# DeltaNet head pipeline: convolution edge bias folded into the ScalarE tap, and the GpSimd weight-split order rearranged

A Trainium2 kernel in raw Bass, reviewed for correctness before it was run.

## The reference

~~~python
import math
import jax, jax.numpy as jnp
from jax import lax
import numpy as np
D_MODEL = 1024
BATCH = 1
SEQ = 256
DEPTH = 2
GRID_W = 64
CTX_LEN = 256
N_HEADS = 16
N_KV_HEADS = 4
HEAD_DIM = 64
GROUP = N_HEADS // N_KV_HEADS
ROPE_THETA = 10000.0
Q_BLOCK = 128
CONV_WIDTH = 3
SC_WIDTH = D_MODEL
DN_HEADS = 8
DN_DIM = 128
DN_CHUNK = 64
D_FF = 2816
N_BRANCH = 3
N_SUB = 3
EPS = 1e-6
ATT_Q = N_HEADS * HEAD_DIM
ATT_KV = N_KV_HEADS * HEAD_DIM
DN_W = DN_HEADS * DN_DIM
BRANCH_W = ATT_Q
SPLIT_SIZES = (ATT_Q, ATT_KV, ATT_KV, SC_WIDTH, SC_WIDTH, SC_WIDTH, 3 * DN_W, DN_W, DN_HEADS, DN_HEADS, DN_HEADS, DN_HEADS, N_BRANCH * D_MODEL)
D_IN_PROJ = ATT_Q + 2 * ATT_KV + 3 * SC_WIDTH + 4 * DN_W + 4 * DN_HEADS + N_BRANCH * D_MODEL
kernel_name = 'hybrid_dit_gqa_shortconv_gdn_macaron'
def _rmsnorm(x, g):
    xf = x.astype(jnp.float32)
    y = xf * lax.rsqrt(jnp.mean(xf * xf, axis=-1, keepdims=True) + EPS)
    return (y * g.astype(jnp.float32)).astype(x.dtype)
def _l2norm(x):
    return x * lax.rsqrt(jnp.sum(x * x, axis=-1, keepdims=True) + EPS)
def _adaln(cond, w, b):
    return (jax.nn.silu(cond) @ w + b).reshape(cond.shape[0], 3 * N_SUB, D_MODEL)
def _modulate(x, g, mod, j):
    return _rmsnorm(x, g) * (1 + mod[:, 3 * j + 1, None]) + mod[:, 3 * j, None]
def _ffn_half(h, mod, j, g, w1, w3, w2):
    u = _modulate(h, g, mod, j)
    return h + 0.5 * mod[:, 3 * j + 2, None] * ((jax.nn.silu(u @ w1) * (u @ w3)) @ w2)
def _split_cols(z):
    return jnp.split(z, [int(s) for s in np.cumsum(SPLIT_SIZES)[:-1]], axis=-1)
def _dwconv(x, w):
    p = w.shape[0] // 2
    return lax.conv_general_dilated(x, w[:, None, :].astype(x.dtype), window_strides=(1,), padding=[(p, p)],
                                    dimension_numbers=('NWC', 'WIO', 'NWC'), feature_group_count=x.shape[-1])
def _rope_2d(rows):
    row = jnp.repeat(jnp.arange(rows, dtype=jnp.float32), GRID_W)
    col = jnp.tile(jnp.arange(GRID_W, dtype=jnp.float32), rows)
    n_freq = HEAD_DIM // 4
    inv = ROPE_THETA ** (-jnp.arange(n_freq, dtype=jnp.float32) / n_freq)
    ang = jnp.concatenate([row[:, None] * inv, col[:, None] * inv], axis=-1)
    return jnp.cos(ang), jnp.sin(ang)
def _apply_rope(x, cos, sin):
    c = cos[None, :, None, :].astype(x.dtype)
    s = sin[None, :, None, :].astype(x.dtype)
    x1, x2 = jnp.split(x, 2, axis=-1)
    return jnp.concatenate([x1 * c - x2 * s, x1 * s + x2 * c], axis=-1)
def _att_qkv(p, q_norm_g, k_norm_g):
    B, T = p[0].shape[:2]
    q = _rmsnorm(p[0].reshape(B, T, N_HEADS, HEAD_DIM), q_norm_g)
    k = _rmsnorm(p[1].reshape(B, T, N_KV_HEADS, HEAD_DIM), k_norm_g)
    v = p[2].reshape(B, T, N_KV_HEADS, HEAD_DIM)
    return q, k, v
def _group(q):
    B, T = q.shape[:2]
    return q.reshape(B, T, N_KV_HEADS, GROUP, HEAD_DIM)
def _attend(q, k, v):
    s = jnp.einsum('bqhgd,bkhd->bhgqk', q * HEAD_DIM ** -0.5, k).astype(jnp.float32)
    p = jax.nn.softmax(s, axis=-1).astype(v.dtype)
    return jnp.einsum('bhgqk,bkhd->bqhgd', p, v)
def _attention_blocked(q, k, v):
    B, T = q.shape[:2]
    nb = T // Q_BLOCK
    qb = jnp.moveaxis(_group(q).reshape(B, nb, Q_BLOCK, N_KV_HEADS, GROUP, HEAD_DIM), 1, 0)
    ob = lax.map(lambda qi: _attend(qi, k, v), qb)
    return jnp.moveaxis(ob, 0, 1).reshape(B, T, ATT_Q)
def _short_conv(p, w):
    return p[3] * _dwconv(p[4] * p[5], w)
def _gated_delta_chunked(q, k, v, g, beta, s0):
    B, T, H, Dk = q.shape
    Dv = v.shape[-1]
    nc = T // DN_CHUNK
    def chunks(t):
        t = t.reshape((B, nc, DN_CHUNK, H) + t.shape[3:])
        return jnp.moveaxis(t, (1, 3), (0, 2))
    qc = chunks(q) * Dk ** -0.5
    kc, vc, bc = chunks(k), chunks(v), chunks(beta)
    gc = jnp.cumsum(chunks(g), axis=-1)
    idx = jnp.arange(DN_CHUNK)
    incl = idx[:, None] >= idx[None, :]
    strict = idx[:, None] > idx[None, :]
    diff = gc[..., :, None] - gc[..., None, :]
    decay_mat = jnp.where(incl, jnp.exp(jnp.where(incl, diff, 0.0)), 0.0)
    kb = kc * bc[..., None]
    a_mat = jnp.where(strict, jnp.einsum('nbhid,nbhjd->nbhij', kb, kc) * decay_mat, 0.0)
    rhs = jnp.concatenate([vc * bc[..., None], kb * jnp.exp(gc)[..., None]], axis=-1)
    sol = lax.linalg.triangular_solve(a_mat, rhs, left_side=True, lower=True, unit_diagonal=True)
    u, w = sol[..., :Dv], sol[..., Dv:]
    attn_intra = jnp.einsum('nbhid,nbhjd->nbhij', qc, kc) * decay_mat
    def step(s, inp):
        q_i, k_i, u_i, w_i, g_i, a_i = inp
        v_new = u_i - jnp.einsum('bhcd,bhde->bhce', w_i, s)
        o = jnp.einsum('bhcd,bhde->bhce', q_i * jnp.exp(g_i)[..., None], s) + jnp.einsum('bhij,bhje->bhie', a_i, v_new)
        g_last = g_i[..., -1:]
        s = s * jnp.exp(g_last)[..., None] + jnp.einsum('bhcd,bhce->bhde', k_i * jnp.exp(g_last - g_i)[..., None], v_new)
        return s, o
    s_fin, o = lax.scan(step, s0, (qc, kc, u, w, gc, attn_intra))
    return jnp.moveaxis(o, (0, 2), (1, 3)).reshape(B, T, H, Dv), s_fin
def _dn_inputs(p, dn_conv):
    y = jax.nn.silu(_dwconv(p[6], dn_conv)).astype(jnp.float32)
    B, T = y.shape[:2]
    q, k, v = [t.reshape(B, T, DN_HEADS, DN_DIM) for t in jnp.split(y, 3, axis=-1)]
    return (_l2norm(q), _l2norm(k), v) + tuple(t.astype(jnp.float32) for t in p[8:12])
def _dn_bidirectional(pl, pc, dn_a_log, dn_dt_bias):
    B = pl[0].shape[0]
    o_lat, o_ctx = None, None
    for d in range(2):
        def prep(p):
            g = -jnp.exp(dn_a_log[d].astype(jnp.float32)) * jax.nn.softplus(p[3 + d] + dn_dt_bias[d].astype(jnp.float32))
            beta = jax.nn.sigmoid(p[5 + d])
            ins = (p[0], p[1], p[2], g, beta)
            return tuple(jnp.flip(t, axis=1) for t in ins) if d == 1 else ins
        s0 = jnp.zeros((B, DN_HEADS, DN_DIM, DN_DIM), jnp.float32)
        oc, sc = _gated_delta_chunked(*prep(pc), s0)
        ol, _ = _gated_delta_chunked(*prep(pl), sc)
        if d == 1:
            oc, ol = jnp.flip(oc, axis=1), jnp.flip(ol, axis=1)
        o_lat = ol if o_lat is None else o_lat + ol
        o_ctx = oc if o_ctx is None else o_ctx + oc
    return o_lat, o_ctx
def _dn_output(o, gate, g):
    B, T = o.shape[:2]
    y = _rmsnorm(o, g) * jax.nn.silu(gate.astype(jnp.float32).reshape(B, T, DN_HEADS, DN_DIM))
    return y.reshape(B, T, DN_W).astype(gate.dtype)
def _merge(att, conv, dn, gz, w_br, w_out):
    gates = jax.nn.sigmoid(gz)
    m = (gates[..., :D_MODEL] * (att @ w_br[0])
         + gates[..., D_MODEL:2 * D_MODEL] * (conv @ w_br[1])
         + gates[..., 2 * D_MODEL:] * (dn @ w_br[2]))
    return m @ w_out
def _token_mixer(u, uc, cos, sin, w_in, b_in, q_norm_g, k_norm_g, sc_conv, dn_conv, dn_a_log, dn_dt_bias,
                 dn_norm_g, w_br, w_out, with_ctx_out):
    pl = _split_cols(u @ w_in + b_in)
    pc = _split_cols(uc @ w_in + b_in)
    ql, kl, vl = _att_qkv(pl, q_norm_g, k_norm_g)
    qc, kc, vc = _att_qkv(pc, q_norm_g, k_norm_g)
    ql, kl = _apply_rope(ql, cos, sin), _apply_rope(kl, cos, sin)
    k_all = jnp.concatenate([kc, kl], axis=1)
    v_all = jnp.concatenate([vc, vl], axis=1)
    att_l = _attention_blocked(ql, k_all, v_all)
    conv_l = _short_conv(pl, sc_conv)
    dn_l, dn_c = _dn_bidirectional(_dn_inputs(pl, dn_conv), _dn_inputs(pc, dn_conv), dn_a_log, dn_dt_bias)
    out_l = _merge(att_l, conv_l, _dn_output(dn_l, pl[7], dn_norm_g), pl[12], w_br, w_out)
    if not with_ctx_out:
        return out_l, None
    B, Lc = uc.shape[:2]
    att_c = _attend(_group(qc), kc, vc).reshape(B, Lc, ATT_Q)
    conv_c = _short_conv(pc, sc_conv)
    out_c = _merge(att_c, conv_c, _dn_output(dn_c, pc[7], dn_norm_g), pc[12], w_br, w_out)
    return out_l, out_c
def setup_inputs(seed: int = 0) -> dict:
    key = jax.random.key(seed)
    ks = jax.random.split(key, 24)
    f32 = jnp.float32
    D = D_MODEL
    def nrm(k, shape, scale):
        return jax.random.normal(k, shape, f32) * scale
    dt = jnp.exp(jax.random.uniform(ks[17], (DEPTH, 2, DN_HEADS), f32, math.log(1e-3), math.log(1e-1)))
    return {
        'x': nrm(ks[0], (BATCH, SEQ, D), 1.0),
        'c': nrm(ks[1], (BATCH, D), 1.0),
        'ctx': nrm(ks[2], (BATCH, CTX_LEN, D), 1.0),
        'c_ctx': nrm(ks[3], (D,), 1.0),
        'w_ada': nrm(ks[4], (DEPTH, D, 3 * N_SUB * D), 0.5 * D ** -0.5),
        'b_ada': nrm(ks[5], (DEPTH, 3 * N_SUB * D), 0.02),
        'norm_g': 1.0 + nrm(ks[6], (DEPTH, N_SUB, D), 0.05),
        'ffn_w1': nrm(ks[7], (DEPTH, 2, D, D_FF), D ** -0.5),
        'ffn_w3': nrm(ks[8], (DEPTH, 2, D, D_FF), D ** -0.5),
        'ffn_w2': nrm(ks[9], (DEPTH, 2, D_FF, D), D_FF ** -0.5),
        'w_in': nrm(ks[10], (DEPTH, D, D_IN_PROJ), D ** -0.5),
        'b_in': nrm(ks[11], (DEPTH, D_IN_PROJ), 0.02),
        'q_norm_g': 1.0 + nrm(ks[12], (DEPTH, HEAD_DIM), 0.05),
        'k_norm_g': 1.0 + nrm(ks[13], (DEPTH, HEAD_DIM), 0.05),
        'sc_conv': nrm(ks[14], (DEPTH, CONV_WIDTH, SC_WIDTH), CONV_WIDTH ** -0.5),
        'dn_conv': nrm(ks[15], (DEPTH, CONV_WIDTH, 3 * DN_W), CONV_WIDTH ** -0.5),
        'dn_a_log': jnp.log(jax.random.uniform(ks[16], (DEPTH, 2, DN_HEADS), f32, 1.0, 16.0)),
        'dn_dt_bias': dt + jnp.log(-jnp.expm1(-dt)),
        'dn_norm_g': 1.0 + nrm(ks[18], (DEPTH, DN_DIM), 0.05),
        'w_br': nrm(ks[19], (DEPTH, N_BRANCH, BRANCH_W, D), BRANCH_W ** -0.5),
        'w_out': nrm(ks[20], (DEPTH, D, D), D ** -0.5),
        'final_norm_g': 1.0 + nrm(ks[21], (D,), 0.05),
    }
def reference(x, c, ctx, c_ctx, w_ada, b_ada, norm_g, ffn_w1, ffn_w3, ffn_w2, w_in, b_in, q_norm_g, k_norm_g,
              sc_conv, dn_conv, dn_a_log, dn_dt_bias, dn_norm_g, w_br, w_out, final_norm_g):
    n = x.shape[1]
    rows = n // GRID_W
    cos, sin = _rope_2d(rows)
    h, hc = x, ctx
    c_ctx_b = c_ctx[None]
    for l in range(DEPTH):
        last = l == DEPTH - 1
        ml = _adaln(c, w_ada[l], b_ada[l])
        mc = _adaln(c_ctx_b, w_ada[l], b_ada[l])
        h = _ffn_half(h, ml, 0, norm_g[l, 0], ffn_w1[l, 0], ffn_w3[l, 0], ffn_w2[l, 0])
        hc = _ffn_half(hc, mc, 0, norm_g[l, 0], ffn_w1[l, 0], ffn_w3[l, 0], ffn_w2[l, 0])
        u = _modulate(h, norm_g[l, 1], ml, 1)
        uc = _modulate(hc, norm_g[l, 1], mc, 1)
        o, oc = _token_mixer(u, uc, cos, sin, w_in[l], b_in[l], q_norm_g[l], k_norm_g[l], sc_conv[l], dn_conv[l],
                             dn_a_log[l], dn_dt_bias[l], dn_norm_g[l], w_br[l], w_out[l], not last)
        h = h + ml[:, 5, None] * o
        h = _ffn_half(h, ml, 2, norm_g[l, 2], ffn_w1[l, 1], ffn_w3[l, 1], ffn_w2[l, 1])
        if not last:
            hc = hc + mc[:, 5, None] * oc
            hc = _ffn_half(hc, mc, 2, norm_g[l, 2], ffn_w1[l, 1], ffn_w3[l, 1], ffn_w2[l, 1])
    return _rmsnorm(h, final_norm_g)
_drawn_inputs = setup_inputs
def setup_inputs(seed=0):
    import zlib
    import numpy as np
    out = dict(_drawn_inputs(seed))
    spreads = {}
    factors = {'ctx': 2.742, 'b_in': 4.514, 'q_norm_g': 8.0, 'k_norm_g': 8.0, 'dn_norm_g': 7.252}
    for name, (base, spread) in spreads.items():
        noise = np.random.default_rng([zlib.crc32(name.encode()), seed]).standard_normal(out[name].shape)
        drawn = base * np.exp(spread * noise) if base else spread * noise
        out[name] = __import__('jax').numpy.asarray(drawn.astype(out[name].dtype))
    for name, factor in factors.items():
        out[name] = (out[name] * factor).astype(out[name].dtype)
    return out
~~~

## The kernel before

This version passed the check below.

Parts that the change does not touch are left out, as marked.

~~~python
from contextlib import ExitStack, contextmanager
import numpy as np
import concourse.bass as bass
from concourse import mybir
D = 1024
KT = D // 128
SEQ, CTX = 256, 256
T = CTX + SEQ
TC = T // 128
DEPTH = 2
HD = 64
NH, NKV = 16, 4
DNH = 8
DFF = 2816
FT = DFF // 128
EPS = 1e-6
NEG = -1.0e30
PIECES = (8, 8, 6)
assert sum(PIECES) == FT
OQ, OK, OV = 0, 1024, 1280
O3, O4, O5 = 1536, 2560, 3584
ODN, OG, OAB, OGZ = 4608, 7680, 8704, 8736
D_IN = 11808
V_KV = 0
V_Q = 4
V_QG, V_KG = 12, 13
V_HEAD = 14
HV = 13
V_CONV = V_HEAD + DNH * HV
CV = 6
V_GZ = V_CONV + KT * CV
V_NG = V_GZ + 24
V_DNG = V_NG + 24
NVL = V_DNG + 1
V_FG = 2 * NVL
V_C = V_FG + KT
V_ADA = V_C + 2 * KT
NV = V_ADA + 2 * 72
C_ID, C_OFF, C_ONE, C_SEL = 0, 128, 256, 384
C_FIRST = 388
C_BLK, C_PERM = 388, 516
C_LV = 644
C_NM = C_LV + 7 * 128
C_CUM = C_NM + 256
C_COS, C_SIN = C_CUM + 256, C_CUM + 512
C_S4 = C_CUM + 768
NC = C_S4 + 32
R_AB, R_DT, R_AL = 0, 32, 48
NR = 64
HB_G, HB_GC, HB_NEG, HB_BETA, HB_KD, HB_TOT = range(6)
HBN = 48
MODS = 72
LEADS = 4
# ... lines 54 to 98 left out
def build(nc, stream, h_in, vecs_in, rows_in, wab_in, consts_in, cond_in, gcd, out):
    f32, f32r, f16 = mybir.dt.float32, mybir.dt.float32r, mybir.dt.float16
    ALU, ACT, AX = mybir.AluOpType, mybir.ActivationFunctionType, mybir.AxisListType
    ds = bass.ds
    P = plan()
    NB = P["blocks"]
    ctx = ExitStack()
    with ctx:
        def sb(name, shape, dt=f32):
            return ctx.enter_context(nc.sbuf_tensor(name, shape, dt))
        def sem(name):
            return ctx.enter_context(nc.semaphore(name))
# ... lines 111 to 144 left out
        bank = [ctx.enter_context(nc.psum_tensor(f"bank{i}", [128, 512], f32)) for i in range(8)]
# ... lines 146 to 160 left out
        SM = m[:, 2048:3072]
# ... lines 162 to 183 left out
        DT = m[:, 0:1024].rearrange("p (d t) -> p d t", d=2)
        Qt = m[:, 1024:2048].rearrange("p (d t) -> p d t", d=2)
        eo = Qt
        AT = m[:, 2048:3072].rearrange("p (d t) -> p d t", d=2)
        IT = m[:, 3072:4096].rearrange("p (d t) -> p d t", d=2)
# ... lines 189 to 202 left out
        PT = gcr
# ... lines 204 to 230 left out
        E = {n: sem(n) for n in (
# ... lines 232 to 239 left out
        A = {n: sem(n) for n in (
            "a_x", "a_sq", "a_sum", "a_rstd", "a_norm", "a_swap", "a_done", "a_vx", "a_vturn", "a_vtok",
            "s_sum", "s_max", "s_exp", "s_scaled", "s_turned", "s_pt", "s_pv", "att_hi", "att_low", "gate_raw")}
        C = {n: sem(n) for n in ("c_vec", "c_p4", "c_out", "c_hi", "br_gate", "mh_ready", "mx_ready")}
        out_ready, out_stored = sem("out_ready"), sem("out_stored")
        block = ctx.enter_context(nc.Block())
        class Steps:
            def __init__(self, eng, s):
                self.eng, self.s, self.base, self.k = eng, s, 0, 0
            def do(self, ins):
                ins.then_inc(self.s, 1)
                self.k += 1
            def sync(self):
                self.eng.wait_ge(self.s, self.base + self.k)
            @contextmanager
# ... lines 255 to 282 left out
        FIRST = ([(t, j) for j0 in (0, 2) for t in range(4) for j in (j0, j0 + 1)],
                 [(t, j) for t in range(4, KT) for j in (0, 1)], [(t, 2) for t in range(4, KT)], [(t, 3) for t in range(4, KT)])
        HALF_FIRST = [*((t, j) for t in range(KT) for j in range(3)), *((t, 3) for t in range(KT))]
        OPENING = ((0, 0), (0, 1), (1, 0), (1, 1), (0, 2), (1, 2), (2, 0), (2, 1), (2, 2), (0, 3), (1, 3), (2, 3),
# ... lines 287 to 362 left out
        def _(pool):
# ... lines 364 to 369 left out
            def heads(l):
                c0 = CTX if l == DEPTH - 1 else 0
                def split(B, j):
                    pool.wait_ge(hi_ready, 4 * B + j + 1)
                    pool.wait_ge(lo_ready, 4 * B + j)
                    pool.tensor_tensor(wlo[:, j, :], raw[:, j, :], whi[:, j, :].bitcast(f32), ALU.subtract).then_inc(lo_ready, 1)
                def masked(f):
                    pool.wait_ge(gcr_loaded, 16 * f + 16)
# ... lines 378 to 382 left out
                def low_squares(b, n):
# ... lines 384 to 386 left out
                    pool.tensor_tensor(hsq[:, n, a:T], x[:, a:T], x[:, a:T], ALU.mult).then_inc(E["low_square"], 1)
                    pool.wait_ge(E["low_square"], k - 1)
                    pool.wait_ge(E["hsq_ready"], 2 * f + n + 1)
                    pool.tensor_tensor(square_lo[n][:, a:T], hsq[:, n, a:T], square_hi[n][:, a:T].bitcast(f32),
                                       ALU.subtract).then_inc(E["low_square"], 1)
                def tail(b):
                    o = l * DNH + b
                    pool.wait_ge(E["bh_ready"], o + 1)
                    pool.tensor_tensor(bl[:, ds(b, 1), c0:T].rearrange("p a t -> p (a t)"), gate[:, c0:T],
                                       bh[:, ds(b, 1), c0:T].rearrange("p a t -> p (a t)").bitcast(f32),
                                       ALU.subtract).then_inc(E["head_ready"], 1)
                def step(b, follow, after=True):
                    o = l * DNH + b
                    pool.wait_ge(E["qn_ready"], o + 1)
                    have(pool, E["on_ready"], o)
                    for d in range(2):
                        pool.wait_ge(E["eg_ready"], 2 * o + d + 1)
                        pool.tensor_tensor(Qt[:, d, c0:T], qkv[:, 0, c0:T], eg[:, d, c0:T], ALU.mult).then_inc(E["qt_ready"], 1)
                    if after:
                        tail(b - 1)
                    pool.wait_ge(E["kq_ready"], o + 1)
                    for d in range(2):
                        pool.wait_ge(E["dt_ready"], 2 * o + d + 1)
                        pool.tensor_tensor(IT[:, d, c0:T], KQs[:, c0:T], DT[:, d, c0:T], ALU.mult).then_inc(E["it_ready"], 1)
                    if follow:
                        masked(o + 1)
                        for n in range(2):
                            low_squares(b + 1, n)
                        split(P[("head", l)][0] + b + 2, 1)
                        split(P[("head", l)][0] + b + 2, 2)
                        split(P[("head", l)][0] + b + 3, 0)
                masked(l * DNH)
                step(0, True, False)
                with pool.Fori(1, DNH - 1) as b:
                    step(b, True)
                step(DNH - 1, False)
                tail(DNH - 1)
            for l in range(DEPTH):
                if l:
                    squares(3 * l)
                squares(3 * l + 1)
                heads(l)
                squares(3 * l + 2)
            squares(3 * DEPTH)
        @block.scalar
        def _(act):
            steps = Steps(act, act_step)
            def split(B, j):
                if isinstance(B, int) and B >= NB:
                    return
                act.wait_ge(raw_in[j], 16 * (B + 1))
                if not (isinstance(B, int) and B == 0):
                    act.wait_ge(panel_done, 4 * (B - 1) + j + 1)
                act.activation(whi[:, j, :], raw[:, j, :], ACT.Copy).then_inc(hi_ready, 1)
            def log_exp():
# ... lines 442 to 444 left out
            def log_mean(out_, sums, n):
                steps.do(act.activation(out_, sums, ACT.Ln, scale=1.0 / n, bias=eps[:, 0:1]))
            def rsqrt(out_, sums, n, ready):
                log_mean(out_, sums, n)
                steps.sync()
                act.activation(out_, out_, ACT.Exp, scale=-0.5).then_inc(ready, 1)
            act.sem_inc(ada_row, 1)
            act.wait_ge(setup_loaded, 32)
            act.activation(onesr[:, :], ones, ACT.Copy)
            act.activation(idr[:, :], ident, ACT.Copy)
            act.activation(nidr[:, :], ident, ACT.Copy, scale=-1.0).then_inc(setup_act, 1)
            act.wait_ge(setup_dve, 1)
            act.activation(cstat[:, :, 0:2], vec[:, V_C:V_C + 16].rearrange("p (k c) -> p k c", c=2), ACT.Silu).then_inc(setup_act, 1)
# ... lines 458 to 484 left out
            def half_norm(n, l, j, B, G):
# ... lines 486 to 488 left out
                def high(k):
# ... lines 490 to 492 left out
                    act.activation(uh[:, t, a:b], half_nut[:, k % 8, :], ACT.Identity,
                                   bias=mod[:, sh + t, c:c + 1]).then_inc(uh_ready, 1)
                high(0)
                have(act, pair_done[1], G + 2)
# ... lines 497 to 594 left out
            def load_cond():
                for n in range(2):
                    act.dma_start(cond[n], cond_in[n:n + 1, :].broadcast_to([128, 1024])).then_inc(h_loaded, 16)
            def ab_rows(l):
                act.wait_ge(ab_acc, l + 1)
                act.activation(abT, bank[6][:, :], ACT.Copy).then_inc(ab_flat, 1)
            def ab_rates(l):
                act.wait_ge(ab_z, 2 * l + 1)
                act.activation(SM[:, 128:192], SM[:, 64:128], ACT.Exp)
                act.activation(SM[:, 192:256], SM[:, 960:1024], ACT.Exp, scale=-1.0)
                steps.do(act.activation(SM[:, 256:272], rows[:, l, R_AL:R_AL + 16], ACT.Exp))
                steps.sync()
                act.activation(SM[:, 320:384], SM[:, 128:192], ACT.Ln, bias=1.0).then_inc(ab_exp, 1)
            def ab_decays(l):
                act.wait_ge(ab_z, 2 * l + 2)
                act.activation(SM[:, 640:704], SM[:, 448:512], ACT.Exp)
                act.activation(SM[:, 704:768], SM[:, 512:576], ACT.Exp)
                act.activation(SM[:, 768:832], SM[:, 576:640], ACT.Exp).then_inc(ab_exp, 1)
            def prep_tap(l, b, n):
                s0 = 1 if l == DEPTH - 1 else 0
                j = (1, 0, 2)[n]
                a = s0 if j == 0 else 0
                act.wait_ge(E["hv_ready"], l * DNH + b + 1)
                act.wait_ge(panel_done, 4 * (P[("head", l)][0] + b) + n + 1)
                if j == 0:
                    wait(act, E["qt_ready"], 2 * (l * DNH + b))
                x = kraw[:, :] if j == 1 else qkv[:, j, :]
                act.activation(x[:, a * CTX:T], bank[n][:, a * CTX:T], ACT.Identity, scale=hv[:, 5 + 3 * j:6 + 3 * j],
                               bias=hx[:, 9 + j:10 + j]).then_inc(E["tap_ready"], 1)
            def load_rows(l, b):
                wait(act, E["qt_ready"], 2 * (l * DNH + b))
                act.dma_start(gcr[:, :, :].rearrange("p d t -> p (d t)"),
                              gcd[ds(l * DNH + b, 1), :].broadcast_to([128, 1024])).then_inc(gcr_loaded, 16)
            def prep_silu(l, b, n, first=False):
                c0 = CTX if l == DEPTH - 1 else 0
                o = l * DNH + b
                j = (1, 0, 2)[n]
                a = c0 if j == 0 else 0
                x = kraw if j == 1 else qkv[:, j, :]
                act.wait_ge(E["conv_ready"], 3 * o + n + 1)
                act.activation(x[:, a:T], x[:, a:T], ACT.Silu).then_inc(E["silu_ready"], 1)
                if j != 2:
                    act.wait_ge(E["silu_ready"], 3 * o + n + 1)
                    if first:
                        wait(act, E["it_ready"], 2 * o)
                    square = hsq[:, n, :] if first else square_hi[n]
                    act.activation(square[:, a:T], x[:, a:T], ACT.Square).then_inc(E["hsq_ready"], 1)
            def first_rsqrt(l):
                c0 = CTX if l == DEPTH - 1 else 0
                o = l * DNH
                act.wait_ge(E["conv_ready"], 3 * o + 3)
                for n, a in ((0, 0), (1, c0)):
                    act.wait_ge(E["l2_sum"], 2 * o + n + 1)
                    rsqrt(hrs[:, n, a:T], bank[4 + 2 * n][:, a:T], 1, E["l2_rstd"])
            def prep_log(l, b):
# ... lines 650 to 652 left out
                for n, a in ((0, 0), (1, c0)):
                    act.wait_ge(E["l2_sum"], 2 * o + n + 1)
                    log_mean(hrs[:, n, a:T], bank[n][:, a:T], 1)
                steps.sync()
                act.sem_inc(pair_done[0], 1)
            def prep_rsqrt(l, b):
                c0 = CTX if l == DEPTH - 1 else 0
                for n, a in ((0, 0), (1, c0)):
                    act.activation(hrs[:, n, a:T], hrs[:, n, a:T], ACT.Exp, scale=-0.5).then_inc(E["l2_rstd"], 1)
            def gate_in(l, b):
                B0, G0 = P[("head", l)]
                c0 = CTX if l == DEPTH - 1 else 0
                act.wait_ge(panel_done, 4 * (B0 + b) + 4)
                act.activation(gpre[:, c0:T], bank[3][:, c0:T], ACT.Identity, bias=hv[:, 3:4]).then_inc(pair_done[1], 1)
            def scan_step(o, s):
                c = chunk(1, s)
# ... lines 669 to 671 left out
                if s < TC - 1:
                    act.activation(vd[:, 1, :], bank[5][:, 128:256], ACT.Identity,
                                   scale=hb[:, hcol(HB_KD, 1, c)]).then_inc(E["vd1_ready"], 1)
                act.activation(vn[:, 1, :], bank[5][:, 128:256], ACT.Identity,
                               scale=hb[:, hcol(HB_BETA, 1, c)]).then_inc(E["vn1_ready"], 1)
            def decays(l, b):
                f = l * DNH + b
# ... lines 679 to 719 left out
            def head(l, b, follow):
                c0 = CTX if l == DEPTH - 1 else 0
                B0, G0 = P[("head", l)]
                B = B0 + b
                o = l * DNH + b - 1
                for v in range(7):
                    for d in range(2):
# ... lines 727 to 729 left out
                        else:
                            act.wait_ge(E["qi_sum"], 2 * o + d + 1)
                            act.activation(X[:, d, :], bank[7 - d][:, :], ACT.Copy, scale=-1.0).then_inc(E["x_ready"], 1)
                        at = 2 * v + d
                        if follow and at == 1:
# ... lines 735 to 759 left out
                for d in range(2):
                    act.wait_ge(E["x2_sum"], 2 * o + d + 1)
                    act.activation(X[:, d, :], bank[7 - d][:, :], ACT.Copy, scale=-1.0).then_inc(E["x2_ready"], 1)
                if follow:
                    prep_rsqrt(l, b)
# ... lines 765 to 824 left out
            def value_in(l, j):
                act.wait_ge(E["a_turned"], 2 * DNH * (l + 1))
                act.wait_ge(panel_done, 4 * P[("kv", l)][0] + j + 3)
                act.activation(vraw[:, j, :], bank[2 + j][:, :], ACT.Identity,
                               bias=vec[:, l * NVL + V_KV + 2 + j:l * NVL + V_KV + 3 + j]).then_inc(A["a_vx"], 1)
                if j:
                    act.wait_ge(A["a_vx"], 2 * l + 2)
                    act.sem_inc(pair_done[1], 1)
            def raw_gates(l):
                B, _ = P[("gates", l)]
# ... lines 835 to 841 left out
            def first_gates(l):
                B, G = P[("gates", l)]
# ... lines 844 to 848 left out
                for t in range(2 if c0 else 0, 4):
                    act.wait_ge(panel_done, 4 * B + t + 1)
                    act.activation(kept[:, t, c0:T], bank[t][:, c0:T], ACT.Sigmoid,
                                   bias=vec[:, l * NVL + V_GZ + t:l * NVL + V_GZ + t + 1]).then_inc(C["br_gate"], 1)
                    if t % 2:
                        act.wait_ge(C["br_gate"], 24 * l + t + 1)
                        act.sem_inc(pair_done[t // 2], 1)
                    split(B + 1, t)
            def branch(l, r):
                B0, G0 = P[("br", l, r)]
                c0 = CTX if l == DEPTH - 1 else 0
                def step(i, last=False):
                    B = B0 + i
                    for k in range(2):
# ... lines 863 to 865 left out
                        act.activation(sil[:, k, c0:T], bank[2 * k][:, c0:T], ACT.Sigmoid,
                                       bias=vec[:, ds(l * NVL + V_GZ + 8 * r + 2 * i + k + (2 if r == 0 else 0), 1)]).then_inc(C["br_gate"], 1)
                        if not (last and k):
                            split(B + 1, 2 * k + 1)
# ... lines 870 to 878 left out
            def bias_in(j, bcol, dst, c0):
                act.activation(dst[:, c0:T], bank[j][:, c0:T], ACT.Identity, bias=vec[:, bcol:bcol + 1]).then_inc(A["a_x"], 1)
            def norm_k(l, k):
                wait(act, A["a_done"], 10 * l + k)
# ... lines 883 to 890 left out
            def attention(l):
                c0 = CTX if l == DEPTH - 1 else 0
                L = l * NVL
                na = 10 * l + 2
                log_exp()
                for j in range(8):
                    B = P[("q", l)][0] + j // 4
# ... lines 898 to 908 left out
                N = len(pairs)
# ... lines 910 to 920 left out
                def gate_raw(t):
                    act.wait_ge(panel_done, 4 * B1 + t + 1)
                    at = L + V_GZ + 8 + t
                    act.activation(held[t][:, c0:T], bank[gate_bank(t)][:, c0:T], ACT.Identity,
                                   bias=vec[:, at:at + 1]).then_inc(A["gate_raw"], 1)
                gate_raw(0)
                for n, (j, kind) in enumerate(pairs):
# ... lines 928 to 952 left out
            def gated(l):
# ... lines 954 to 960 left out
                act.wait_ge(panel_done, 4 * B1 + 7)
                act.activation(held[6][:, c0:T], bank[2][:, c0:T], ACT.Sigmoid, bias=vec[:, at + 6:at + 7]).then_inc(C["br_gate"], 1)
                split(B1 + 2, 2)
                split(B1 + 2, 3)
# ... lines 965 to 968 left out
                act.wait_ge(panel_done, 4 * B1 + 15)
                act.activation(held[7][:, c0:T], bank[2][:, c0:T], ACT.Sigmoid, bias=vec[:, at + 7:at + 8]).then_inc(C["br_gate"], 1)
                split(B1 + 4, 2)
                split(B1 + 4, 3)
            def conv(l):
                B0, G0 = P[("conv", l)]
                c0 = CTX if l == DEPTH - 1 else 0
                with steps.loop(0, 2, 0) as i:
                    B = B0 + 3 * i
                    n0 = 8 * l + 4 * i
                    for t in range(4):
# ... lines 980 to 984 left out
                        act.activation(c4[:, c0:T], bank[q % 4][:, c0:T], ACT.Identity,
                                       bias=cvec[:, t * CV:t * CV + 1]).then_inc(C["c_p4"], 1)
                        split(B + (q + 1) // 4 + 1, (q + 1) % 4)
                        split(B + (q + 2) // 4 + 1, (q + 2) % 4)
# ... lines 989 to 1037 left out
        def _(dve):
            steps = Steps(dve, dve_step)
            stt = dve.scalar_tensor_tensor
            def split(B, j):
                if isinstance(B, int) and B >= NB:
                    return
                dve.wait_ge(hi_ready, 4 * B + j + 1)
                dve.tensor_tensor(wlo[:, j, :], raw[:, j, :], whi[:, j, :].bitcast(f32), ALU.subtract).then_inc(lo_ready, 1)
            for s in (*pair_done, mod_sums, E["head_ready"], E["eo_ready"], E["on_ready"], C["c_out"]):
                dve.sem_inc(s, 1)
# ... lines 1048 to 1054 left out
            def modulation(q, s):
# ... lines 1056 to 1061 left out
                dve.tensor_tensor(mod[:, ds(t, 1), :].rearrange("p a n -> p (a n)"), msum[:, s, :],
                                  vec[:, ds(V_ADA + t, 1)].broadcast_to([128, 2]), ALU.add).then_inc(ada_used, 1)
            def mods_ready(n):
                dve.wait_ge(ada_used, n)
# ... lines 1066 to 1081 left out
            def half_norm(n, l, j, B, G):
# ... lines 1083 to 1096 left out
                def low(k):
# ... lines 1098 to 1100 left out
                    stt(out=ul[:, t, a:b], in0=half_nut[:, k % 8, :], scalar=mod[:, sh + t, c:c + 1], in1=uh[:, t, a:b].bitcast(f32),
                        op0=ALU.add, op1=ALU.subtract).then_inc(u_ready, 1)
                gain(l, j)
                dve.wait_ge(norm_gain, n + 1)
# ... lines 1105 to 1154 left out
            def first_norm():
# ... lines 1156 to 1165 left out
                for t in range(KT):
                    if t < 4:
                        split(0, t)
                    dve.wait_ge(uh_ready, t + 1)
                    dve.tensor_tensor(ul[:, t, :], first_nut[:, t, :], uh[:, t, :].bitcast(f32), ALU.subtract).then_inc(u_ready, 1)
                    if t + 2 < KT:
                        affine(t + 2)
# ... lines 1173 to 1214 left out
            def ffn(l, f):
                c0 = CTX if l == DEPTH - 1 and f == 1 else 0
                tile0 = (2 * l + f) * FT
                for p, tiles in enumerate(PIECES):
# ... lines 1219 to 1224 left out
                    def step(i, first):
                        B, G, n0 = B0 + i, G0 + i, tile0 + 2 * i
                        for k in range(2):
                            if c0:
# ... lines 1229 to 1237 left out
                                dve.tensor_tensor(bh[:, ds(2 * i + k, 1), 0:CTX].rearrange("p a t -> p (a t)"), hbuf[:, k, c0:T],
                                                  bh[:, ds(2 * i + k, 1), c0:T].rearrange("p a t -> p (a t)").bitcast(f32),
                                                  ALU.subtract).then_inc(hid_ready, 1)
                                continue
                            split(B + 1, 2 * k)
# ... lines 1243 to 1250 left out
                            dve.tensor_tensor(bl[:, ds(2 * i + k, 1), c0:T].rearrange("p a t -> p (a t)"), hbuf[:, k, c0:T],
                                              bh[:, ds(2 * i + k, 1), c0:T].rearrange("p a t -> p (a t)").bitcast(f32),
                                              ALU.subtract).then_inc(hid_ready, 1)
                            if q0 is not None and not first:
                                modulation(q0 + 4 * i + 2 * k + 1, 1)
# ... lines 1256 to 1288 left out
            def ab_gates(l):
# ... lines 1290 to 1292 left out
                steps.sync()
                al = SM[:, 256:272].rearrange("p (c n) -> p c n", c=1).broadcast_to([128, TC, 16])
                stt(out=q3(384), in0=q3(384), scalar=-1.0, in1=al, op0=ALU.mult, op1=ALU.mult).then_inc(g_ready, 1)
                steps.do(dve.reciprocal(q(832), q(832)))
            def ab_totals(l):
                dve.wait_ge(gc_sum, l + 1)
                dve.tensor_copy(q(448), bank[7][:, 128:192])
                steps.do(dve.tensor_copy(q(512), bank[7][:, 192:256]))
                steps.sync()
                dve.tensor_copy(q(896).rearrange("p (h d c) -> p h d c", h=DNH, d=2),
                                q(448).rearrange("p (c d h) -> p h d c", c=TC, d=2)).then_inc(gct_ready, 1)
                dve.tensor_tensor(q(576), q(512), q(448), ALU.subtract).then_inc(ab_z, 1)
            def ab_rows(l):
                dve.wait_ge(gct_turned, l + 1)
                dve.tensor_copy(SM[0:64, 0:128], bank[7][0:64, 256:384]).then_inc(gct_copied, 1)
            def ab_table(l):
                dve.wait_ge(ab_exp, 2 * l + 2)
                dve.wait_ge(ab_z, 2 * l + 2)
                steps.do(dve.tensor_scalar(q(640), q(640), -1.0, None, ALU.mult))
                steps.do(dve.tensor_tensor(q(768), q(768), q(832), ALU.mult))
                steps.sync()
                for kind, src in ((HB_G, 384), (HB_GC, 448), (HB_NEG, 640), (HB_BETA, 832), (HB_KD, 768), (HB_TOT, 704)):
                    for d in range(2):
                        dst = tab[:, :, (kind * 2 + d) * 4:(kind * 2 + d) * 4 + 4]
                        s = q(src).rearrange("p (c d h) -> p h d c", c=TC, d=2)[:, :, d, :]
                        last = dve.tensor_copy(dst, s)
                last.then_inc(tab_ready, 1)
            def head_vectors(l):
                v0 = V_HEAD + l * NVL
                taken = vec[:, v0:v0 + DNH * HV].rearrange("p (b n) -> p b n", b=DNH)
                e = [htab[:, :, HV + 3 * i:HV + 3 * i + 3] for i in range(4)]
                dve.tensor_copy(htab[:, :, 0:HV], taken)
                for i in range(3):
                    tap = taken[:, :, 4:13].rearrange("p b (j i) -> p b j i", j=3)[:, :, :, i]
                    last = dve.tensor_tensor(e[i], tap, taken[:, :, 0:3], ALU.mult)
                steps.do(last)
                steps.sync()
                steps.do(dve.tensor_tensor(e[3], e[0], e[1], ALU.add))
                steps.sync()
                steps.do(dve.tensor_tensor(e[3], e[3], e[2], ALU.add))
                steps.sync()
            def prep_vec(l, b):
                G0 = P[("head", l)][1]
                have(dve, pair_done[1], G0 + b)
                dve.tensor_copy(hvx[:, :], htab[:, ds(b, 1), :].rearrange("p a n -> p (a n)")).then_inc(E["hv_ready"], 1)
            def prep_decay(l, b):
                f = l * DNH + b
                wait(dve, E["dt_ready"], 2 * f)
                dve.tensor_scalar(hgc[:, :], tab[:, ds(b, 1), 8 * HB_GC:8 * HB_GC + 8].rearrange("p a n -> p (a n)"), -1.0, None,
                                  ALU.mult).then_inc(E["hgc_ready"], 1)
            def prep_conv(l, b, n, first=True, second=True):
                c0 = CTX if l == DEPTH - 1 else 0
                s0 = c0 // CTX
                o = l * DNH + b
                j = (1, 0, 2)[n]
                a = s0 if j == 0 else 0
                x = kraw[:, :] if j == 1 else qkv[:, j, :]
                y = x.rearrange("p (s t) -> p s t", s=2)[:, a:2, :]
                tap = lambda i: hv[:, 4 + 3 * j + i:5 + 3 * j + i]
                p = bank[n][:, :].rearrange("p (s t) -> p s t", s=2)[:, a:2, :]
                edges = y[:, :, 0:256:255]
                bias = hx[:, j:j + 7:6].rearrange("p (a w) -> p a w", a=1).broadcast_to([128, 2 - a, 2])
                if first:
                    dve.wait_ge(E["hv_ready"], o + 1)
                    dve.wait_ge(E["tap_ready"], 3 * o + n + 1)
                    steps.do(dve.tensor_tensor(edges, edges, bias, ALU.subtract))
                    steps.sync()
                    steps.do(stt(out=y[:, :, 1:256], in0=p[:, :, 0:255], scalar=tap(0), in1=y[:, :, 1:256], op0=ALU.mult, op1=ALU.add))
                if second:
                    steps.sync()
                    stt(out=y[:, :, 0:255], in0=p[:, :, 1:256], scalar=tap(2), in1=y[:, :, 0:255],
                        op0=ALU.mult, op1=ALU.add).then_inc(E["conv_ready"], 1)
            def k_norm(l, b):
                o = l * DNH + b
                dve.wait_ge(E["l2_rstd"], 2 * o + 1)
                dve.tensor_tensor(qkv[:, 1, :], kraw[:, :], hrs[:, 0, :], ALU.mult).then_inc(E["kn_ready"], 1)
            def q_norm(l, b):
                c0 = CTX if l == DEPTH - 1 else 0
                o = l * DNH + b
                dve.wait_ge(E["l2_rstd"], 2 * o + 2)
                stt(out=qkv[:, 0, c0:T], in0=qkv[:, 0, c0:T], scalar=128 ** -0.5, in1=hrs[:, 1, c0:T],
                    op0=ALU.mult, op1=ALU.mult).then_inc(E["qn_ready"], 1)
            def output_and_front(l, b, output, front):
                c0 = CTX if l == DEPTH - 1 else 0
                o, f = l * DNH + b - 1, l * DNH + b
                def low_a(d):
                    dve.wait_ge(E["dt_ready"], 2 * f + d + 1)
                    for c in range(TC):
                        s = slice(128 * c, 128 * c + 128)
                        last = stt(out=AT[:, d, s], in0=Gs[:, s], scalar=hb[:, hcol(HB_BETA, d, c)], in1=DT[:, d, s],
                                   op0=ALU.mult, op1=ALU.mult)
# ... lines 1384 to 1391 left out
                if front:
# ... lines 1393 to 1398 left out
                    if output:
                        dve.wait_ge(lo_ready, 4 * (P[("head", l)][0] + b + 1) + 3)
                        split(P[("head", l)][0] + b + 1, 3)
                if front:
# ... lines 1403 to 1418 left out
            def head(l, b, follow):
                B = P[("head", l)][0] + b
# ... lines 1421 to 1434 left out
                for d in range(2):
                    dve.wait_ge(E["q_sum"], 14 * o + 12 + d + 1)
                    dve.tensor_tensor(c4d(XT[:, d, :]), bc(ident, TC, 128), c4d(bank[4 + d][:, :]), ALU.subtract).then_inc(E["xt_ready"], 1)
                    if not follow and d == 0:
                        split(B + 1, 1)
                for d in range(2):
                    dve.wait_ge(E["lx_sum"], 2 * o + d + 1)
                    dve.tensor_tensor(c4d(Sm[:, d, :]), c4d(bank[4 + d][:, :]), bc(ident, TC, 128), ALU.subtract).then_inc(E["sm_ready"], 1)
                if not follow:
                    split(B + 1, 2)
                for d in range(2):
                    dve.wait_ge(E["xf_sum"], 2 * o + d + 1)
                    dve.tensor_tensor(XTf[:, d, :], XT[:, d, :].bitcast(f32), bank[7 - d][:, :], ALU.subtract).then_inc(E["xf_ready"], 1)
                dve.wait_ge(E["it_ready"], 2 * o + 2)
                for s in range(TC):
# ... lines 1450 to 1454 left out
                                in1=vtok[:, 128 * c:128 * c + 128], op0=ALU.mult, op1=ALU.add).then_inc(E["r_ready"], 1)
                    c = chunk(0, s)
                    dve.wait_ge(E["y_sum"], 8 * o + 2 * s + 1)
                    if s < TC - 1:
                        dve.tensor_scalar(vd[:, 0, :], bank[4][:, 128:256], hb[:, hcol(HB_KD, 0, c)], None,
                                          ALU.mult).then_inc(E["vd_ready"], 1)
                    dve.tensor_scalar(vn[:, 0, :], bank[4][:, 128:256], hb[:, hcol(HB_BETA, 0, c)], None,
                                      ALU.mult).then_inc(E["vn_ready"], 1)
                    if s < TC - 1:
                        for d in range(2):
                            c = chunk(d, s)
                            dve.wait_ge(E["ds_sum"], 6 * o + 2 * s + d + 1)
                            if s == 0:
                                dve.tensor_copy(St[:, 0, d, :], state_bank(d, follow)).then_inc(E["s_ready"], 1)
                            else:
                                dve.wait_ge(E["s_ready"], 6 * o + 2 * (s - 1) + d + 1)
                                stt(out=St[:, s % 2, d, :], in0=St[:, (s - 1) % 2, d, :], scalar=hb[:, hcol(HB_TOT, d, c)],
                                    in1=state_bank(d, follow), op0=ALU.mult, op1=ALU.add).then_inc(E["s_ready"], 1)
                if not follow:
                    split(B + 1, 3)
                    if l == DEPTH - 1:
                        split(B + 2, 0)
                        split(B + 2, 1)
                output_and_front(l, b, True, follow)
            HSTEPS = 6
            def heads(l):
                B0 = P[("head", l)][0]
                if l == 0:
                    dve.wait_ge(tables_loaded, 16)
                head_vectors(l)
                prep_vec(l, 0)
                ab_logits(l)
                prep_conv(l, 0, 0)
                ab_gates(l)
                prep_conv(l, 0, 1)
                split(B0 + 1, 0)
                ab_totals(l)
                prep_conv(l, 0, 2)
                ab_rows(l)
                split(B0 + 1, 1)
                ab_table(l)
                dve.wait_ge(tab_ready, l + 1)
                prep_decay(l, 0)
                output_and_front(l, 0, False, True)
                split(B0 + 1, 2)
                split(B0 + 1, 3)
                split(B0 + 2, 0)
                with steps.loop(1, DNH - 1, HSTEPS) as b:
                    head(l, b, True)
                head(l, DNH - 1, True)
                head(l, DNH, False)
                for t in range(2 if l == DEPTH - 1 else 0, 4):
                    split(P[("gates", l)][0] + 1, t)
            def m_low(l, t):
                c0 = CTX if l == DEPTH - 1 else 0
                dve.wait_ge(C["mh_ready"], 8 * l + t + 1)
                low = uh[:, t, 0:CTX] if c0 else ul[:, t, :]
                dve.tensor_tensor(low, m3[:, t, c0:T], uh[:, t, c0:T].bitcast(f32), ALU.subtract).then_inc(C["mx_ready"], 1)
            def branch(l, r):
                B0, G0 = P[("br", l, r)]
                c0 = CTX if l == DEPTH - 1 else 0
                n0 = (3 * l + r) * 8
                def step(i, last=False):
                    B = B0 + i
# ... lines 1519 to 1567 left out
            def attention(l):
                c0 = CTX if l == DEPTH - 1 else 0
                L = l * NVL
# ... lines 1571 to 1575 left out
                N = len(pairs)
                def out_low(n):
                    if last_of(pairs, n):
                        j = pairs[n][0]
                        dve.wait_ge(A["att_hi"], 8 * l + j + 1)
                        dve.tensor_tensor(bl[:, j, c0:T], bank[0][:, c0:T], bh[:, j, c0:T].bitcast(f32),
                                          ALU.subtract).then_inc(A["att_low"], 1)
                splits = att_splits(l)
                for n, (j, kind) in enumerate(pairs):
# ... lines 1585 to 1634 left out
            def conv(l):
# ... lines 1636 to 1642 left out
                with steps.loop(0, 2, 4 * 4 - 2) as i:
                    B = B0 + 3 * i
# ... lines 1645 to 1726 left out
        def _(pe):
            mm = pe.matmul
            def paired(B, j, x, kts, ready, lo, hi):
                if lo == 0:
                    pe.wait_ge(lo_ready, 4 * B + j + 1)
# ... lines 1732 to 1740 left out
                if hi == 3 * kts:
                    last.then_inc(panel_done, 1)
            def panel(B, j, xh, xl, c0, kts=KT, ready=None, lo=0, hi=None, to=None, c1=T, done=panel_done, pair=None):
                hi = 3 * kts if hi is None else hi
                if pair is not None:
# ... lines 1746 to 1839 left out
            def ffn(l, f, n):
                c0 = CTX if l == DEPTH - 1 and f == 1 else 0
                tile0 = (2 * l + f) * FT
                for p, tiles in enumerate(PIECES):
                    B0, G0 = P[("up", l, f, p)]
                    def step(i, first):
                        B, G = B0 + i, G0 + i
# ... lines 1847 to 1901 left out
            def projections(l, b, issued, follow):
                B0, G0 = P[("head", l)]
                c0 = CTX if l == DEPTH - 1 else 0
                B, G = B0 + b, G0 + b
# ... lines 1906 to 1919 left out
            def output_and_front(l, b, output, front, project):
# ... lines 1921 to 1954 left out
                for d in range(2):
# ... lines 1956 to 1963 left out
                    project(fill[2])
            def head(l, b, follow):
                c0 = CTX if l == DEPTH - 1 else 0
                project = projections(l, b, 48, follow)
# ... lines 1968 to 2185 left out
            def attention(l):
# ... lines 2187 to 2191 left out
                N = len(pairs)
# ... lines 2193 to 2326 left out
def _tables():
# ... lines 2328 to 2343 left out
    GW = 64
# ... lines 2345 to 2348 left out
    c[:, C_COS:C_COS + 256] = np.tile(cos, (4, 1))
    c[:, C_SIN:C_SIN + 256] = np.tile(np.concatenate([-sin, sin]), (2, 1))
# ... lines 2351 to 2365 left out
def _stream(w_ada, ffn_w1, ffn_w3, ffn_w2, w_in, w_br, w_out):
    P = plan()
# ... lines 2368 to 2455 left out
def kernel(**inputs):
# ... lines 2457 to 2470 left out
    aps = [nc.dram_tensor(k, v.shape, mybir.dt.float32, kind="ExternalInput").ap() for k, v in arrays.items()]
    out = nc.dram_tensor("out", (D, SEQ), mybir.dt.float32, kind="ExternalOutput").ap()
    gcd = nc.dram_tensor("gc_rows", (DEPTH * DNH, 1024), mybir.dt.float32, kind="Internal").ap()
# ... lines 2474 to 2477 left out
~~~

## The change

The depthwise convolution of each DeltaNet head previously added the full bias sum everywhere, and VectorE then subtracted the missing tap's share at the two edge columns of each sequence. The new version precomputes edge biases once per layer in `htab`. ScalarE then writes the centre tap in three pieces, each with its own bias, which removes one VectorE instruction and one wait per projection. On GpSimd, the low-part split of panel 0 of the block after next moves behind the `Qt`, `tail` and `IT` work of the following head, so that work no longer waits for that weight panel. `HSTEPS` drops to match the shorter VectorE sequence.

~~~diff
--- before.py
+++ after.py
@@ -407,15 +407,16 @@
                     pool.wait_ge(E["kq_ready"], o + 1)
                     for d in range(2):
                         pool.wait_ge(E["dt_ready"], 2 * o + d + 1)
                         pool.tensor_tensor(IT[:, d, c0:T], KQs[:, c0:T], DT[:, d, c0:T], ALU.mult).then_inc(E["it_ready"], 1)
+                    if after:
+                        split(P[("head", l)][0] + b + 2, 0)
                     if follow:
                         masked(o + 1)
                         for n in range(2):
                             low_squares(b + 1, n)
                         split(P[("head", l)][0] + b + 2, 1)
                         split(P[("head", l)][0] + b + 2, 2)
-                        split(P[("head", l)][0] + b + 3, 0)
                 masked(l * DNH)
                 step(0, True, False)
                 with pool.Fori(1, DNH - 1) as b:
                     step(b, True)
@@ -618,10 +619,13 @@
                 act.wait_ge(panel_done, 4 * (P[("head", l)][0] + b) + n + 1)
                 if j == 0:
                     wait(act, E["qt_ready"], 2 * (l * DNH + b))
                 x = kraw[:, :] if j == 1 else qkv[:, j, :]
-                act.activation(x[:, a * CTX:T], bank[n][:, a * CTX:T], ACT.Identity, scale=hv[:, 5 + 3 * j:6 + 3 * j],
-                               bias=hx[:, 9 + j:10 + j]).then_inc(E["tap_ready"], 1)
+                y, p = (v.rearrange("p (s t) -> p s t", s=2)[:, a:2, :] for v in (x, bank[n][:, :]))
+                for lo, hi, e in ((1, CTX - 1, 9), (0, 1, 0), (CTX - 1, CTX, 6)):
+                    last = act.activation(y[:, :, lo:hi], p[:, :, lo:hi], ACT.Identity, scale=hv[:, 5 + 3 * j:6 + 3 * j],
+                                          bias=hx[:, e + j:e + j + 1])
+                last.then_inc(E["tap_ready"], 1)
             def load_rows(l, b):
                 wait(act, E["qt_ready"], 2 * (l * DNH + b))
                 act.dma_start(gcr[:, :, :].rearrange("p d t -> p (d t)"),
                               gcd[ds(l * DNH + b, 1), :].broadcast_to([128, 1024])).then_inc(gcr_loaded, 16)
@@ -1330,8 +1334,11 @@
                 steps.do(dve.tensor_tensor(e[3], e[0], e[1], ALU.add))
                 steps.sync()
                 steps.do(dve.tensor_tensor(e[3], e[3], e[2], ALU.add))
                 steps.sync()
+                dve.tensor_tensor(e[0], e[3], e[0], ALU.subtract)
+                steps.do(dve.tensor_tensor(e[2], e[3], e[2], ALU.subtract))
+                steps.sync()
             def prep_vec(l, b):
                 G0 = P[("head", l)][1]
                 have(dve, pair_done[1], G0 + b)
                 dve.tensor_copy(hvx[:, :], htab[:, ds(b, 1), :].rearrange("p a n -> p (a n)")).then_inc(E["hv_ready"], 1)
@@ -1349,15 +1356,11 @@
                 x = kraw[:, :] if j == 1 else qkv[:, j, :]
                 y = x.rearrange("p (s t) -> p s t", s=2)[:, a:2, :]
                 tap = lambda i: hv[:, 4 + 3 * j + i:5 + 3 * j + i]
                 p = bank[n][:, :].rearrange("p (s t) -> p s t", s=2)[:, a:2, :]
-                edges = y[:, :, 0:256:255]
-                bias = hx[:, j:j + 7:6].rearrange("p (a w) -> p a w", a=1).broadcast_to([128, 2 - a, 2])
                 if first:
                     dve.wait_ge(E["hv_ready"], o + 1)
                     dve.wait_ge(E["tap_ready"], 3 * o + n + 1)
-                    steps.do(dve.tensor_tensor(edges, edges, bias, ALU.subtract))
-                    steps.sync()
                     steps.do(stt(out=y[:, :, 1:256], in0=p[:, :, 0:255], scalar=tap(0), in1=y[:, :, 1:256], op0=ALU.mult, op1=ALU.add))
                 if second:
                     steps.sync()
                     stt(out=y[:, :, 0:255], in0=p[:, :, 1:256], scalar=tap(2), in1=y[:, :, 0:255],
@@ -1475,9 +1478,9 @@
                     if l == DEPTH - 1:
                         split(B + 2, 0)
                         split(B + 2, 1)
                 output_and_front(l, b, True, follow)
-            HSTEPS = 6
+            HSTEPS = 3
             def heads(l):
                 B0 = P[("head", l)][0]
                 if l == 0:
                     dve.wait_ge(tables_loaded, 16)
~~~

## The check

The check is the build for the chip, then a run in the instruction-level simulator with its race detector on. The run must end, and the outputs must be finite and agree with the reference within bounds. The ways it can end:

A. it passes
B. a data race: two accesses to the same memory (SBUF, PSUM or DRAM) that nothing orders, a PSUM bank conflict among them
C. a semaphore race: a wait that different increments can meet, or an increment or clear that is not ordered with a wait and can change what the wait sees
D. deadlock or hang: instructions wait on each other for ever, whether the build finds the cycle, the simulator stops, or the run times out
E. NaN or inf turns up in an output or on the way
F. wrong values: finite, but they differ from the reference by more than the check allows
G. a read of memory that was never written or still holds another tile's data, or an access out of bounds
H. the build refuses the kernel: no space, an operand or instruction that the hardware rules do not allow, or a check of the builder such as low-precision accumulation
I. the chip stops the program with an error

## The review, before the run

**Edge bias algebra.** `hx[3i+j]` is `e[i][j]`, the bias times tap i, and `e[3]` is their sum. The old code added `hx[9+j]` everywhere, then subtracted `hx[j]` at column 0 and `hx[j+6]` at column 255. The new `e[0]` is `e3-e0` and the new `e[2]` is `e3-e2`. The three pieces use e = 9, 0 and 6 at columns 1..254, 0 and 255. These give the same values, and no column is missed or written twice. With `a=1` only the latent segment is touched, as before.

**Table hazards.** `steps.sync()` after the last `e[3]` add covers both the read of `e[3]` and the earlier reads of `e[0]` and `e[2]`. The two in-place subtracts write disjoint columns. Only the second increments, but VectorE finishes in order, and the following `steps.sync()` precedes `prep_vec`. Past the sum in `e[3]`, `e[1]` stays unused, as before.

**Three activations, one increment.** Only `last.then_inc(E["tap_ready"], 1)` signals. The Trainium skill's TensorE page gives ScalarE a strict FIFO queue, and the passing code already relies on this (`onesr`, `idr`, then `nidr` with the one increment). The count stays one per projection, so `3 * o + n + 1` still fits.

**`hvx` reuse.** `prep_vec` overwrites it after `pair_done[1]`. `gate_in` raises that semaphore for the fourth panel, after the taps in ScalarE order. VectorE no longer reads `hx`.

**VectorE chain.** The first `stt` reads columns 1..255 after `tap_ready`. The second waits through `steps.sync()`. The edge `do` is gone, leaving one `do` for each of three projections, so `HSTEPS = 3` agrees with the old 6 = 3 × 2.

**Coverage of the moved split.** The old code ran `split(B0+b+3, 0)` for b = 0..6, which is blocks B0+3..B0+9. The new code runs `split(B0+b+2, 0)` for b = 1..7, the same seven blocks. B0+2 panel 0 is still VectorE's, in `heads`. The last call falls in `step(DNH - 1, False)`, where `after` is true.

**Order inside the loop.** GpSimd waits `lo_ready >= 4B` before panel 0, then does panels 1 and 2. VectorE waits for `+ 3` before panel 3. Increments therefore stay in block order.

**Deadlock.** The moved split now follows `Qt(b)`, `tail(b-1)` and `IT(b)`. These need the front of head b and the output of head b-1. The split feeds panel 0 of block B0+b+2, which is projected a head later, so no cycle appears. `masked(o+1)` already stood behind this split.

**Buffers reached earlier.** `Qt` is still held by `on_ready` and `qn_ready`. `IT` is held by `kq_ready` and `dt_ready`.

**Least trusted place: the hand-over at block B0+9.** GpSimd splits panel 0 and VectorE splits panels 1 to 3 in `head(l, DNH, False)`. The VectorE `split` waits only on `hi_ready`. Its `split(B + 1, 1)` comes before `dve.wait_ge(E["it_ready"], 2 * o + 2)`.

Formerly panel 0 preceded `tail(6)`, `Qt(7)` and `IT(7)` in GpSimd order, so any wait on those also covered it. Now it follows `IT(7)`. If nothing else orders the two, count `4*(B0+9)+1` could come from VectorE's panel 1. TensorE could then read an unwritten-for-this-block `wlo[:, 0, :]`, and a raw reload waiting on that count could start too soon.

By time GpSimd should be well ahead. `IT(7)` is ready early in the seven solve rounds, and the high part of panel 0 precedes that of panel 1. VectorE reaches its split only after `q_sum` of the last round. The elided VectorE rounds may hold an explicit `lo_ready` wait, like the one before panel 3. The shown lines do not close this suspicion.

**Shapes and numerics.** The slices `[128, 2, 254]` and `[128, 2, 1]` match between input and output, all fp32. The rounding change is negligible.

Chances: A 0.59, B 0.08, C 0.22, D 0.04, E 0.01, F 0.03, G 0.01, H 0.02, I 0.00.

Forecast: A

## The result

The version failed with a semaphore race.

~~~text
SemaphoreRace: DVE (I-7957) increments semaphore 105:lo_ready from 105 to 106 and is not ordered after SP (I-25459)'s wait for it >= 105, which can be met by Pool (I-1668) (incremented it to 105) and also by this update: on hardware the wait may pass after either.
~~~

## The repair

A later version passed the same check. Against the failing version:

~~~diff
--- before.py
+++ after.py
@@ -1433,18 +1433,19 @@
                         at = 2 * (v - 1) + d
                         if follow and at in (2, 6, 10):
                             prep_conv(l, b, at // 4, second=False)
                         if follow and at in (4, 8, 11):
                             prep_conv(l, b, (at - 1) // 4 if at == 11 else at // 4 - 1, first=False)
                 for d in range(2):
                     dve.wait_ge(E["q_sum"], 14 * o + 12 + d + 1)
                     dve.tensor_tensor(c4d(XT[:, d, :]), bc(ident, TC, 128), c4d(bank[4 + d][:, :]), ALU.subtract).then_inc(E["xt_ready"], 1)
                     if not follow and d == 0:
+                        dve.wait_ge(lo_ready, 4 * (B + 1) + 1)
                         split(B + 1, 1)
                 for d in range(2):
                     dve.wait_ge(E["lx_sum"], 2 * o + d + 1)
                     dve.tensor_tensor(c4d(Sm[:, d, :]), c4d(bank[4 + d][:, :]), bc(ident, TC, 128), ALU.subtract).then_inc(E["sm_ready"], 1)
                 if not follow:
                     split(B + 1, 2)
                 for d in range(2):
                     dve.wait_ge(E["xf_sum"], 2 * o + d + 1)
                     dve.tensor_tensor(XTf[:, d, :], XT[:, d, :].bitcast(f32), bank[7 - d][:, :], ALU.subtract).then_inc(E["xf_ready"], 1)
~~~

## Why

**The numbers.** A split of panel j in block B raises `lo_ready` to `4 * B + j + 1`. So 105 is block 26, panel 0, and 106 is block 26, panel 1.

Only one place shown has GpSimd split panel 0 of a block and VectorE split panel 1. It is the last head, where VectorE runs `head(l, DNH, False)`. There B is B0+8, so `split(B + 1, 1)` is for B0+9. Block 26 then means B0 = 17, which fits layer 0. This is worked back from the message, since `plan()` is left out.

**The unordered pair.** Before the hand-over, `lo_ready` stands at 104. That last increment is VectorE's `split(P[("head", l)][0] + b + 1, 3)` with b = 7, which has its own wait for 103.

Two splits then remain open:
- GpSimd's panel 0, the moved `split(P[("head", l)][0] + b + 2, 0)` in `step(DNH - 1, False)`. It waits for `hi_ready` 105 and `lo_ready` 104.
- VectorE's panel 1. The VectorE `split` waits only for `hi_ready` 106.

In the simulated run GpSimd came first, to 105, and VectorE second, to 106. Nothing enforces that. With VectorE first, panel 1 brings the count to 105, and SP's wait for `>= 105` passes with panel 0 not yet split. That is the message: the wait "can be met by Pool (I-1668) (incremented it to 105) and also by this update".

**Why the move exposed it.** Formerly the same split ended `step` of head 6. It stood before the `Qt` products of head 7, `tail(6)` and the `IT` products of head 7. Any semaphore from those that reached VectorE before `split(B + 1, 1)`, directly or through another engine, also proved panel 0 done.

Now the split follows all of them. The only GpSimd increment after it in `heads` is `head_ready` from `tail(DNH - 1)`. That call waits for `bh_ready` of head 7, and VectorE reaches that head's output step only at the end of `head(l, DNH, False)`, after its panel 1 split. VectorE's own `it_ready` wait also stands after the split.

**The repair.** `dve.wait_ge(lo_ready, 4 * (B + 1) + 1)` before `split(B + 1, 1)` makes VectorE wait for 105. At 104 only GpSimd's increment can produce it, so values again name panels. This cures the fault, since it adds the missing order. One wait suffices, because VectorE's panels 2 and 3 follow it in program order. `head` serves both layers, so layer 1's same hand-over is covered. The repaired version passed, so the wait closes no cycle.

The edge biases in `head_vectors`, the three-piece tap and `HSTEPS = 3` play no part. The repair leaves them alone and passes. Inside the head loop the hand-over was already sound: GpSimd waits for `4 * B + j`, and VectorE waits for the third panel before the fourth.

**Not settled.** The chain that ordered the pair in the version before is in lines left out. So is SP's code, so what its wait guards is inferred. Moving the GpSimd split back ahead of the head 7 work should also pass, as the earlier version did; that is not run with the rest of this change.

## On a chip

Yes, if VectorE ever overtook GpSimd there. TensorE's `pe.wait_ge(lo_ready, 4 * B + j + 1)` could pass with an old block's low part in `wlo[:, 0, :]`, and SP could reload `raw[:, 0, :]` before GpSimd has read it, giving wrong numbers without an error. This rests on the kernel's code, with SP's reload inferred, and on the Trainium skill's page "Trainium Architecture — The Big Picture", by which engines run in parallel and only semaphores order them; how often the timing would allow it is not shown.

## The review in hindsight

The review named the cause and the place, block B0+9, with the right pair of engines, semaphore and consequences. It still forecast A, with C at 0.22.

The step that went wrong is "By time GpSimd should be well ahead." That puts expected timing where an ordering line was needed. The review had already noted that the VectorE `split` "waits only on `hi_ready`" and that the panel 1 split comes before the `it_ready` wait. The rest of its hope lay on a wait in lines not shown.

The printed code could have narrowed that hope. Listing what GpSimd signals in `heads` after the moved split in `step(DNH - 1, False)` leaves only `head_ready` from `tail(DNH - 1)`, which waits for head 7's output. So no indirect chain through GpSimd's later work was likely to reach VectorE in time. What remained was a wait on `lo_ready` itself, by VectorE before its split or by an engine that VectorE waits for; the printed branch for the following head has exactly such a wait while this branch shows none. That should have put C above A.

Its checks of the edge biases, the `HSTEPS` count and the panel coverage were sound, and the repaired version keeps those lines.

## What to carry to other kernels

When one counting semaphore is raised by several engines, and a wait on it can be met by one engine's increment and also by another's, each hand-over from one engine to the next needs a wait that proves the earlier count, because the count does not say who raised it. When an instruction is moved later on its engine, list the signals that used to follow it and now come before it: an order that rested on those alone is lost. Treat "that engine will be ahead" as no order at all, and look hardest at the trips outside the loop, where a different engine takes over.
